# Two-layer transformer with MLA, GQA, differential and memory attention, plus routed experts

A Trainium2 kernel in raw Bass, and a series of changes to it. Each change is traced through the code, then its result is given.

The kernel runs two layers over 256 tokens. Each layer has three gated attention branches and a memory attention; the FFN of the last layer is replaced by eight routed experts worked in one or two rounds. Every engine has its own instruction stream, and only counted semaphores order the streams. SP loads weight tiles into `raw`, ACT and Vector split them into `w_hi` and `w_lo`, and the tensor engine multiplies the parts into PSUM banks, where accumulator groups rotate through banks 4 to 7 by `acc_bank`. The tensor engine announces groups on `s_acc` and `s_used`, and Vector returns banks on `s_acc_free`. Vector orders its own dependent instructions mostly with `link`, with `own_rows`, or through waits on other engines that have already waited for it.

## The inputs

The reference program's inputs, by name, type and shape:

~~~text
x: float32 [1, 256, 1024]
mem: float32 [1, 256, 1024]
mix_pre_g: float32 [2, 1024]
mix_post_g: float32 [2, 1024]
w_in: float32 [2, 1024, 6048]
mla_q_norm_g: float32 [2, 384]
mla_w_q_up: float32 [2, 384, 768]
mla_kv_norm_g: float32 [2, 256]
mla_w_kv_up: float32 [2, 256, 1024]
gqa_q_norm_g: float32 [2, 64]
gqa_k_norm_g: float32 [2, 64]
diff_lambda_q1: float32 [2, 32]
diff_lambda_k1: float32 [2, 32]
diff_lambda_q2: float32 [2, 32]
diff_lambda_k2: float32 [2, 32]
diff_subln_g: float32 [2, 64]
w_branch: float32 [2, 3, 512, 1024]
w_out: float32 [2, 1024, 1024]
mem_pre_g: float32 [2, 1024]
mem_post_g: float32 [2, 1024]
mem_norm_g: float32 [2, 1024]
mem_wq: float32 [2, 1024, 1024]
mem_wkv: float32 [2, 1024, 2048]
mem_wo: float32 [2, 1024, 1024]
ffn_pre_g: float32 [2, 1024]
ffn_post_g: float32 [2, 1024]
dense_w_gate: float32 [1, 1024, 2816]
dense_w_up: float32 [1, 1024, 2816]
dense_w_down: float32 [1, 2816, 1024]
moe_w_router: float32 [1, 1024, 8]
moe_b_router: float32 [1, 8]
moe_w_gate: float32 [1, 8, 1024, 2816]
moe_w_up: float32 [1, 8, 1024, 2816]
moe_w_down: float32 [1, 8, 2816, 1024]
~~~

## The kernel

This version passes the check below. Parts that the changes do not touch are left out, as marked.

~~~python
import concourse.bass as bass
from concourse import mybir
from contextlib import ExitStack
D = 1024
SEQ = 256
P = 128
NT = SEQ // P
DEPTH = 2
MEM_LEN = 256
EPS = 1e-6
MLA_H, Q_LORA, KV_LORA, NOPE, ROT, MLA_V = 8, 384, 256, 64, 32, 64
GQA_QH, GQA_KVH, HD = 8, 2, 64
DIFF_H, DQK, DV, DROT = 8, 32, 64, 8
BW = 512
NBR = 3
MEM_H, MEM_HD = 4, 256
F = 2816
NE = 8
QK_MLA = NOPE + ROT
C_ROPE = Q_LORA + KV_LORA
C_GQA = C_ROPE + ROT
N1 = C_GQA + (GQA_QH + 2 * GQA_KVH) * HD
# ... lines 23 to 25 left out
FB = 256
NSTEP = F // FB
LAMBDA_INIT = [0.8 - 0.6 * (2.718281828459045 ** (-0.3 * layer)) for layer in range(DEPTH)]
SG_Q, SG_KV, SG_GQ, SG_GK, SG_SUB, SG_LAM, SG_N = 0, 384, 640, 704, 768, 832, 960
RC_M, RS_M, RC_A, RS_A, RC_P, RS_P, R_N = 0, 16, 32, 64, 96, 100, 104
RAW_SLOTS, UNIT_SLOTS = 6, 4
LOOP_UNITS = 12
# ... lines 33 to 41 left out
class Counts:
    def __init__(self):
        self.unit = 0
        self.done = 0
        self.acc = 0
        self.rdy = 0
        self.acc_hi = 0
        self.pt = 0
# ... lines 50 to 56 left out
def build(nc, A):
    f32, f32r, i32 = mybir.dt.float32, mybir.dt.float32r, mybir.dt.int32
    ACT, ALU, AX = mybir.ActivationFunctionType, mybir.AluOpType, mybir.AxisListType.X
    ctx = ExitStack()
    WIDTHS = unit_widths()
    LAYER_UNITS = len(WIDTHS)
    FFN_UNITS = 6 * NSTEP
# ... lines 64 to 70 left out
    with ctx:
        def sb(name, shape, dt=f32):
            return ctx.enter_context(nc.sbuf_tensor(name, shape, dt))
        def sem(name):
            return ctx.enter_context(nc.semaphore(name))
# ... lines 76 to 80 left out
        ZU = sb("ZU", [P, NT, 2048])
# ... lines 82 to 85 left out
        Z = sb("Z", [P, NT, N2])
# ... lines 87 to 89 left out
        PT = sb("PT", [P, 2, 512])
# ... lines 91 to 111 left out
        ps = ctx.enter_context(nc.psum_tensor("ps", [P, 8, 512], f32))
# ... lines 113 to 117 left out
        def small(n, shape_t=True):
            v = Zf[:, 256 + 16 * n:272 + 16 * n]
            return v.rearrange("p (t e) -> p t e", t=2)
        LG, EQ, CC, OH1, OH2, L2, GATE, MASK, RANKM = (small(n) for n in range(9))
        M1, M2, I1, EX, W1, W2 = (Zf[:, 420 + 2 * n:422 + 2 * n] for n in range(6))
        MX, NR = Zf[:, 440:441], Zf[:, 441:442]
# ... lines 124 to 163 left out
        s_tope = sem("top_exp_ready")
        s_rank = sem("ranks_ready")
        s_rounds = sem("rounds_ready")
        s_oh = sem("onehot_ready")
        s_gath = sem("gather_ready")
        s_ohT = sem("onehotT_copied")
        s_gath_hi = sem("gather_hi_copied")
# ... lines 171 to 175 left out
        def acc_bank(a):
            return 4 + a % 4
        def hi_slot(us):
            return us % UNIT_SLOTS
        def raw_of(us):
            t = us // 2
            off = width_of(us - 1) if us % 2 else 0
            return raw[:, t % RAW_SLOTS, off:off + width_of(us)]
        def act_split(act, us, it=0):
# ... lines 185 to 190 left out
        def dve_split(dve, us, it=0):
            w = width_of(us)
            dve.wait_ge(s_hi, it * LOOP_UNITS + (us + 1))
            nc.vector.tensor_tensor(w_lo[:, hi_slot(us), 0:w], raw_of(us),
                                    w_hi[:, hi_slot(us), 0:w].bitcast(f32), ALU.subtract).then_inc(s_lo, 1)
        blk = ctx.enter_context(nc.Block())
        @blk.sync
        def _(sp):
            sp.dma_start(x[:, :, :], A["x"][0].rearrange("(t p) d -> p t d", p=P)).then_inc(s_x, 16)
            n = [0]
            def chunks(W, k0, nk, c0, nc_):
                return W[k0 * P:(k0 + nk) * P, c0:c0 + nc_].rearrange("(k p) n -> p k n", p=P)
            def put(ts, parts, it=0):
                if ts >= RAW_SLOTS:
                    sp.wait_ge(s_lo, it * LOOP_UNITS + 2 * (ts - RAW_SLOTS) + 2)
                slot = ts % RAW_SLOTS
                for off, nk, w, src in parts:
                    dst = raw[:, slot, off:off + nk * w].rearrange("p (k n) -> p k n", k=nk)
                    sp.dma_start(dst, src).then_inc(s_raw[slot], 16)
            def block(W, k_chunks, c0, w):
                for k0 in range(0, k_chunks, 4):
                    nk = min(4, k_chunks - k0)
                    parts = [(0, 2, w, chunks(W, k0, 2, c0, w)),
                             (2 * w, nk - 2, w, chunks(W, k0 + 2, nk - 2, c0, w))]
                    put(n[0], parts)
                    n[0] += 1
# ... lines 217 to 231 left out
            def ffn(Wg, Wu, Wd, row_in, row_h, tile0, it0):
                gate_up(Wg, Wu, row_in, 0, tile0, it0)
                with sp.Fori(0, (NSTEP - 1) // 2) as i:
                    it = it0 + i
                    for j in range(2):
                        gate_up(Wg, Wu, row_in, i * (2 * FB) + FB * (j + 1), tile0 + 2 + 3 * j, it)
                        down(Wd, row_h + i * (2 * FB) + FB * j, tile0 + 4 + 3 * j, it)
                down(Wd, row_h + FB * (NSTEP - 1), tile0 + 3 * NSTEP - 1, it0)
# ... lines 240 to 247 left out
                def gated(br):
                    for half in range(2):
                        block(w_in, 8, GATE0 + D * br + 512 * half, 512)
                        block(A["w_branch"][L, br], 4, 512 * half, 512)
# ... lines 252 to 265 left out
            def experts(r):
                with sp.Fori(0, NE // 2) as pr:
                    it = sp.snap(pr * 11 + 11 * (NE // 2) * r)
                    for e in range(2):
                        ffn(Wg, Wu, Wd, pr * (2 * D) + D * e, pr * (2 * F) + F * e, n[0] + 3 * NSTEP * e, it)
            experts(0)
            sp.wait_ge(s_rounds, 1)
# ... lines 273 to 279 left out
        def _(pool):
            GAINS = ["mix_pre_g", "mem_norm_g", "mix_post_g", "mem_pre_g", "mem_post_g", "ffn_pre_g", "ffn_post_g"]
            order = [(g, L) for L in range(DEPTH) for g in GAINS]
            chain, requests, used = [0], [0], [0]
            def load_gain(k):
                g, L = order[k]
                nc.gpsimd.dma_start(gains[:, k % 2, :], A[g][L].partition_broadcast(P)).then_inc(s_gain[k % 2], 16)
# ... lines 287 to 297 left out
            def rsqrt(*parts):
                requests[0] += 1
                pool.wait_ge(s_ssq, requests[0])
                for c0, c1, n in parts:
                    step(nc.gpsimd.tensor_scalar(ms[:, c0:c1], ssq[:, c0:c1], 1.0 / n, EPS, ALU.mult, ALU.add))
                c0, c1 = parts[0][0], parts[-1][1]
                nc.gpsimd.tensor_tensor(rstd[:, c0:c1], ms[:, c0:c1], mhalf[:, c0:c1], ALU.pow).then_inc(s_rstd, 1)
            def norm():
                rsqrt((0, 2, D))
# ... lines 307 to 334 left out
        def _(act):
# ... lines 336 to 347 left out
            def acc_hi(dst):
                c.rdy += 1
                act.wait_ge(s_acc, c.rdy)
                nc.scalar.activation(dst, bank(c.acc, dst), ACT.Copy).then_inc(s_acc_hi, 1)
                c.acc += 1
            def bank(a, dst):
# ... lines 354 to 356 left out
                v = ps[:, acc_bank(a), 0:w]
                return v.rearrange("p (k t) -> p k t", k=dst.shape[1]) if len(dst.shape) == 3 else v
            def pt_copy(dst, scale=1.0):
                act.wait_ge(s_pt, c.pt + 1)
                rows = dst.shape[0]
                src = ps[0:rows, 2 + c.pt % 2, 0:512].rearrange("p (h t) -> p h t", h=2) if len(dst.shape) == 3 \
                    else ps[0:rows, 2 + c.pt % 2, 0:dst.shape[1]]
                nc.scalar.activation(dst, src, ACT.Copy, scale=scale).then_inc(s_pt_copied, 1)
                c.pt += 1
            def attention(n, diff=False):
                pt_of, first = {}, c.sc
                for s in range(n + 1):
                    if s < n:
                        u = c.sc
                        act.wait_ge(s_max, u + 1)
                        if s >= 2 and not diff:
                            act.wait_ge(s_pt, pt_of[s - 2] + 1)
                        if s >= 2 and diff:
                            act.wait_ge(s_comb, c.comb + s - 1)
                        for hh in range(2):
                            ins = nc.scalar.activation(Pr[:, u % 2, 256 * hh:256 * hh + 256],
                                                       ps[:, u % 2, 256 * hh:256 * hh + 256], ACT.Exp,
                                                       bias=nmax[:, u % 4, hh:hh + 1],
                                                       accum_out=sums[:, u % 4, hh:hh + 1])
                        ins.then_inc(s_p, 1)
                        c.sc += 1
                    if s >= 1:
                        pt_of[s - 1] = c.pt
                        v = (first + s - 1) % 2
                        pt_copy(PT[:, v, 0:256] if diff else PT[:, v, :])
                if diff:
                    c.comb += n
            def transposed(hi, k0, widths):
                for w in widths:
                    acc_hi(hi[:, k0:k0 + w, :])
                    k0 += w
            def gated():
                for half in range(2):
                    assert c.acc % 4 == 0
                    advance(c.done + 4)
                    c.done += 6
                    advance(c.done + 2)
                    act.wait_ge(s_used, c.done - 2)
                    if half:
                        act.wait_ge(s_acc_free, c.acc)
                    nc.scalar.activation(E4[:, :, :], ps[:, 4:6, :], ACT.Exp, scale=-1.0).then_inc(s_gexp, 1)
                    c.acc += 4
                    c.gates += 1
                    advance(c.done + 4)
# ... lines 406 to 410 left out
            def skip_attention(n):
                c.acc += n
                c.rdy += n
            def ffn(step0, u0, it0, nt):
                def silu(j, k, it, last):
                    act.wait_ge(s_used, it * LOOP_UNITS + last)
                    if not (step0 + j == 0):
                        act.wait_ge(s_hid, it * 2 + (step0 + j))
                    src = ps[:, 4:6, 0:FB] if nt == 2 else ps[:, 4 + k, 0:FB]
                    dst = sl[:, :].rearrange("p (t n) -> p t n", t=2) if nt == 2 else sl[:, 0:FB]
                    nc.scalar.activation(dst, src, ACT.Silu).then_inc(s_silu, 1)
                def hidT(j, par, it):
                    act.wait_ge(s_hidT, it * 2 + (step0 + j + 1))
                    nc.scalar.activation(hidT_hi[:, :, 0:P * nt],
                                         ps[:, 6 + par, 0:2 * P * nt].rearrange("p (k t) -> p k t", k=2),
                                         ACT.Copy).then_inc(s_hidT_hi, 1)
                for k in (2, 3):
                    act_split(act, u0 + k, it0)
                silu(0, 0, it0, u0 + 4)
                for k in (4, 5):
                    act_split(act, u0 + k, it0)
                with act.Fori(0, (NSTEP - 1) // 2) as i:
                    it = it0 + i
                    for j in range(2):
                        u = u0 + 4 + 6 * j
                        for k in (2, 3):
                            act_split(act, u + k, it)
                        hidT(j, j, it)
                        for k in (4, 5):
                            act_split(act, u + k, it)
                        silu(j + 1, (j + 1) % 2, it, u + 4)
                        for k in (6, 7):
                            act_split(act, u + k, it)
# ... lines 444 to 449 left out
            for L in range(DEPTH):
                transposed(hT_hi, 0, (2, 2, 2, 2))
                linear(3, 4)
                if L == 0:
                    act.wait_ge(s_lamq, 1)
                else:
                    act.wait_ge(s_lamq, 2)
                nc.scalar.activation(lam[:, 2:4], lam[:, 0:2], ACT.Exp).then_inc(s_lame, 1)
# ... lines 458 to 500 left out
                c.done += 4
                advance(c.done + (2 if L == 0 else 0))
                c.acc += 4
                transposed(hT_hi, 0, (2, 2, 2, 2))
                if L == 0:
# ... lines 506 to 508 left out
                    advance(c.done + 4)
            act.wait_ge(s_acc, c.rdy + 1)
            hrow = hT_hi[:, :, :].rearrange("p (t a) b -> p t (a b)", t=NT)
            nc.scalar.activation(hrow, ZU[:, :, 0:D], ACT.Copy).then_inc(s_hrow_hi, 1)
# ... lines 513 to 516 left out
            def gather_hi(e, q):
                act.wait_ge(s_gath, q * 2 + (e + 1))
                nc.scalar.activation(ohT[:, e, :], ps[:, 7, 0:SEQ], ACT.Copy).then_inc(s_ohT, 1)
                nc.scalar.activation(oT_hi[:, :, 0:P],
# ... lines 521 to 527 left out
            with act.Fori(0, nr) as r:
                with act.Fori(0, NE // 2) as pr:
                    q = act.snap(r * (NE // 2) + pr)
                    it = act.snap(q * 11)
                    u0, st = FFN0[1], NSTEP
# ... lines 533 to 543 left out
                    y_hi(1, q)
        @blk.vector
        def _(dve):
            V = nc.vector
            c = Counts()
            def link(ins):
                c.chain += 1
                ins.then_inc(s_chain, 1)
                dve.wait_ge(s_chain, c.chain)
            def advance(limit):
                while c.unit < limit:
                    dve_split(dve, c.unit)
                    c.unit += 1
            def rows_done(ins):
                c.rows += 1
                ins.then_inc(s_rows, 1)
            def transposed(lo, hi, k0, widths):
                for w in widths:
                    dve.wait_ge(s_acc_hi, c.acc_hi + 1)
                    src = ps[:, acc_bank(c.acc), 0:w * SEQ].rearrange("p (k t) -> p k t", k=w)
                    V.tensor_tensor(lo[:, k0:k0 + w, :], src, hi[:, k0:k0 + w, :].bitcast(f32),
                                    ALU.subtract).then_inc(s_acc_free, 1)
                    c.acc += 1
                    c.rdy += 1
                    c.acc_hi += 1
                    k0 += w
            def evac(dst, w):
                V.tensor_copy(dst, ps[:, acc_bank(c.acc), 0:w]).then_inc(s_acc_free, 1)
                c.acc += 1
            def linear(blocks, units, dst, w):
                for b in range(blocks):
                    c.done += units
                    advance(c.done + 4)
                    dve.wait_ge(s_used, c.done)
                    for t in range(NT):
                        evac(dst(b, t), w)
            def own_rows():
                dve.wait_ge(s_acc_free, c.acc)
            def sum_squares(src, parts):
                if c.acc:
                    own_rows()
                last = len(parts) * NT - 1
                n = at = 0
                for c0, c1, s in parts:
                    for t in range(NT):
                        ins = V.tensor_tensor_reduce(out=scratch[:, at:at + c1 - c0], in0=src[:, t, c0:c1],
                                                     in1=src[:, t, c0:c1], scale=1.0, scalar=0.0, op0=ALU.mult,
                                                     op1=ALU.add, accum_out=ssq[:, s + t:s + t + 1])
                        if n == last:
                            ins.then_inc(s_ssq, 1)
                        n += 1
                        at += c1 - c0
                c.norm += 1
                dve.wait_ge(s_rstd, c.norm)
            def wait_gain():
                k = c.gain
                dve.wait_ge(s_gain[k % 2], 16 * (k // 2 + 1))
                c.gain += 1
                return k % 2
            def pre_norm(src, dst):
                sum_squares(src, [(0, D, 0)])
                g = wait_gain()
                for t in range(NT):
                    ins = V.scalar_tensor_tensor(dst[:, t, :], src[:, t, :], rstd[:, t:t + 1], gains[:, g, :],
                                                 ALU.mult, ALU.mult)
                ins.then_inc(s_gain_used, 1)
            def post_norm(done=None):
                sum_squares(S1, [(0, D, 0)])
                g = wait_gain()
                for t in range(NT):
                    ins = V.scalar_tensor_tensor(scratch[:, D * t:D * t + D], S1[:, t, :], rstd[:, t:t + 1],
                                                 gains[:, g, :], ALU.mult, ALU.mult)
                ins.then_inc(s_gain_used, 1)
                dve.wait_ge(s_gain_used, c.gain)
                ins = V.tensor_tensor(x[:, :, :], x[:, :, :], scratch[:, 0:NT * D].rearrange("p (t d) -> p t d", t=NT),
                                      ALU.add)
                if done is None:
                    link(ins)
                else:
                    ins.then_inc(done, 1)
            def rotate(view, dst, cos0, sin0, heads, half):
                n = heads * 2 * half
                own_rows()
                for t in range(NT):
                    v = view(t)
                    a = scratch[:, 0:n].rearrange("p (h a d) -> p h a d", h=heads, a=2)
                    b = scratch[:, n:2 * n].rearrange("p (h a d) -> p h a d", h=heads, a=2)
                    co = rope[:, t, cos0:cos0 + half].unsqueeze(1).unsqueeze(1).broadcast_to([P, heads, 2, half])
                    si = rope[:, t, sin0:sin0 + half].unsqueeze(1).unsqueeze(1).broadcast_to([P, heads, 2, half])
                    V.tensor_tensor(a, v, co, ALU.mult)
                    link(V.tensor_tensor(b, v, si, ALU.mult))
                    d = dst(t)
                    V.tensor_tensor(d[0], a[:, :, 0, :], b[:, :, 1, :], ALU.subtract)
                    ins = V.tensor_tensor(d[1], a[:, :, 1, :], b[:, :, 0, :], ALU.add)
                    if t + 1 < NT:
                        link(ins)
                return ins
            def attention(n, out, hd, diff=False):
                u0 = c.sc
                for s in range(n + 2):
                    if s < n:
                        u = u0 + s
                        dve.wait_ge(s_sc, u + 1)
                        V.tensor_reduce(nmax[:, u % 4, :], ps[:, u % 2, :].rearrange("p (h k) -> p h k", h=2), AX,
                                        ALU.max, negate=True).then_inc(s_max, 1)
                    if 1 <= s <= n:
                        u = u0 + s - 1
                        dve.wait_ge(s_p, u + 1)
                        link(V.reciprocal(rsum[:, u % 4, :], sums[:, u % 4, :]))
                        if diff:
                            link(V.tensor_tensor(rsum[:, u % 4, 1:2], rsum[:, u % 4, 1:2], nlam[:, :], ALU.mult))
                            if s >= 3:
                                dve.wait_ge(s_pt, c.pt + s - 2)
                            link(V.tensor_scalar(Ad[:, u % 2, :], Pr[:, u % 2, 256:512], rsum[:, u % 4, 1:2], None,
                                                 ALU.mult))
                            V.scalar_tensor_tensor(Ad[:, u % 2, :], Pr[:, u % 2, 0:256], rsum[:, u % 4, 0:1],
                                                   Ad[:, u % 2, :], ALU.mult, ALU.add).then_inc(s_comb, 1)
                    if s >= 2:
                        u = u0 + s - 2
                        c.rdy += 1
                        dve.wait_ge(s_acc, c.rdy)
                        dst = out(s - 2)
                        if diff:
                            V.tensor_copy(dst, ps[:, acc_bank(c.acc), 0:hd]).then_inc(s_acc_free, 1)
                        else:
                            src = ps[:, acc_bank(c.acc), 0:2 * hd].rearrange("p (h d) -> p h d", h=2)
                            V.tensor_tensor(dst, src, rsum[:, u % 4, :].unsqueeze(2).broadcast_to([P, 2, hd]),
                                            ALU.mult).then_inc(s_acc_free, 1)
                        c.acc += 1
                c.sc += n
                c.pt += n
            def gated(br):
                for half in range(2):
                    advance(c.done + 4)
                    c.done += 6
                    advance(c.done + 2)
                    dve.wait_ge(s_gexp, c.gates + 1)
                    link(V.tensor_scalar(E4[:, :, :], E4[:, :, :], 1.0, None, ALU.add))
                    link(V.reciprocal(E4[:, :, :], E4[:, :, :]))
                    advance(c.done + 4)
                    dve.wait_ge(s_used, c.done)
                    m = S1[:, :, 512 * half:512 * half + 512]
                    if br == 0:
                        V.tensor_tensor(m, E4[:, :, :], ps[:, 6:8, :], ALU.mult).then_inc(s_acc_free, 4)
                    else:
                        link(V.tensor_tensor(E4[:, :, :], E4[:, :, :], ps[:, 6:8, :], ALU.mult))
                        V.tensor_tensor(m, m, E4[:, :, :], ALU.add).then_inc(s_acc_free, 4)
                    c.acc += 4
                    c.gates += 1
            def ffn(step0, u0, it0, nt, between=None):
                def hidden(j, k, it):
                    dve.wait_ge(s_silu, it * 2 + (step0 + j + 1))
                    if not (step0 + j == 0):
                        dve.wait_ge(s_hidT, it * 2 + (step0 + j))
                    up = ps[:, 4:6, FB:2 * FB] if nt == 2 else ps[:, 4 + k, FB:2 * FB]
                    a = sl[:, :].rearrange("p (t n) -> p t n", t=2) if nt == 2 else sl[:, 0:FB]
                    h = hid[:, :].rearrange("p (t n) -> p t n", t=2) if nt == 2 else hid[:, 0:FB]
                    V.tensor_tensor(h, a, up, ALU.mult).then_inc(s_hid, 1)
                for k in (2, 3):
                    dve_split(dve, u0 + k, it0)
                hidden(0, 0, it0)
                if between is not None:
                    between()
                for k in (4, 5):
                    dve_split(dve, u0 + k, it0)
                with dve.Fori(0, (NSTEP - 1) // 2) as i:
                    it = it0 + i
                    for j in range(2):
                        u = u0 + 4 + 6 * j
                        for k in (2, 3):
                            dve_split(dve, u + k, it)
                        hidT(step0, j, j, it, nt)
                        for k in (4, 5):
                            dve_split(dve, u + k, it)
                        hidden(j + 1, (j + 1) % 2, it)
                        for k in (6, 7):
                            dve_split(dve, u + k, it)
            def hidT(step0, j, par, it, nt):
                dve.wait_ge(s_hidT_hi, it * 2 + (step0 + j + 1))
                V.tensor_tensor(hidT_lo[:, :, 0:P * nt],
                                ps[:, 6 + par, 0:2 * P * nt].rearrange("p (k t) -> p k t", k=2),
                                hidT_hi[:, :, 0:P * nt].bitcast(f32), ALU.subtract).then_inc(s_hidT_lo, 1)
            dve.wait_ge(s_x, 16)
            for L in range(DEPTH):
# ... lines 728 to 744 left out
                for t in range(NT):
                    for c0, c1, s, g in ((0, Q_LORA, 0, SG_Q), (Q_LORA, C_ROPE, 2, SG_KV)):
                        ins = V.scalar_tensor_tensor(Z[:, t, c0:c1], Z[:, t, c0:c1], rstd[:, s + t:s + t + 1],
                                                     sg[:, g:g + c1 - c0], ALU.mult, ALU.mult)
                rows_done(ins)
                transposed(oT_lo, oT_hi, 0, (1, 1, 1, 2))
                linear(2, 2, lambda b, t: ZU[:, t, Q_LORA * b:Q_LORA * b + Q_LORA], Q_LORA)
                KF = ZU[:, :, 768:1536].rearrange("p t (h d) -> p t h d", d=QK_MLA)
                VM = ZU[:, :, 1536:2048]
# ... lines 754 to 758 left out
                    kv = ps[:, acc_bank(c.acc), :].rearrange("p (h a d) -> p h a d", h=4, a=2)
                    V.tensor_copy(KF[:, t, 4 * hf:4 * hf + 4, 0:NOPE], kv[:, :, 0, :])
                    V.tensor_copy(VM[:, t, 256 * hf:256 * hf + 256].rearrange("p (h d) -> p h d", h=4),
                                  kv[:, :, 1, :]).then_inc(s_acc_free, 1)
                    c.acc += 1
                Q = ZU[:, :, 0:768].rearrange("p t (h d) -> p t h d", d=QK_MLA)
                link(rotate(lambda t: Q[:, t, :, NOPE:].rearrange("p h (a d) -> p h a d", a=2),
                       lambda t: (Q[:, t, :, NOPE:NOPE + 16], Q[:, t, :, NOPE + 16:]), RC_M, RS_M, MLA_H, 16))
                KR = Z[:, :, C_ROPE:C_ROPE + ROT]
                link(rotate(lambda t: KR[:, t, :].rearrange("p (h a d) -> p h a d", h=1, a=2),
                       lambda t: (KR[:, t, 0:16].unsqueeze(1), KR[:, t, 16:32].unsqueeze(1)), RC_M, RS_M, 1, 16))
                for t in range(NT):
                    ins = V.tensor_copy(KF[:, t, :, NOPE:], KR[:, t, :].unsqueeze(1).broadcast_to([P, MLA_H, ROT]))
                rows_done(ins)
                O = ZU[:, :, 0:BW]
                def out_pair(n):
                    return O[:, n % 2, P * (n // 2):P * (n // 2) + P].rearrange("p (h d) -> p h d", h=2)
                c.pt += 8
                attention(8, out_pair, HD)
                QKH = GQA_QH + GQA_KVH
                G = Z[:, :, C_GQA:C_GQA + QKH * HD]
                transposed(oT_lo, oT_hi, 0, (2, 2))
                gated(0)
                own_rows()
                for t in range(NT):
                    sq = scratch[:, QKH * HD * t:QKH * HD * (t + 1)]
                    link(V.tensor_tensor(sq, G[:, t, :], G[:, t, :], ALU.mult))
                    ins = V.tensor_reduce(ssq[:, QKH * t:QKH * t + QKH],
                                          sq.rearrange("p (h d) -> p h d", d=HD), AX, ALU.add)
                ins.then_inc(s_ssq, 1)
                c.norm += 1
                dve.wait_ge(s_rstd, c.norm)
                for t in range(NT):
                    v = G[:, t, :].rearrange("p (h d) -> p h d", d=HD)
                    link(V.tensor_tensor(v, v, rstd[:, QKH * t:QKH * t + QKH].unsqueeze(2).broadcast_to([P, QKH, HD]),
                                         ALU.mult))
                    V.tensor_tensor(v[:, 0:GQA_QH, :], v[:, 0:GQA_QH, :],
                                    sg[:, SG_GQ:SG_GQ + HD].unsqueeze(1).broadcast_to([P, GQA_QH, HD]), ALU.mult)
                    link(V.tensor_tensor(v[:, GQA_QH:, :], v[:, GQA_QH:, :],
                                         sg[:, SG_GK:SG_GK + HD].unsqueeze(1).broadcast_to([P, GQA_KVH, HD]), ALU.mult))
                G4 = G.rearrange("p t (h a d) -> p t h a d", a=2, d=HD // 2)
                rows_done(rotate(lambda t: G4[:, t], lambda t: (G4[:, t, :, 0, :], G4[:, t, :, 1, :]), RC_A, RS_A,
                                 QKH, HD // 2))
                c.pt += 5
                attention(8, out_pair, HD)
                transposed(oT_lo, oT_hi, 0, (1, 1, 1, 1))
                gated(1)
                linear(3, 4, lambda b, t: Z[:, t, W2C * b:W2C * b + W2C], W2C)
                R = Z[:, :, 0:1024].rearrange("p t (h d) -> p t h d", d=DQK)
                rows_done(rotate(lambda t: R[:, t, :, 0:DROT].rearrange("p h (a d) -> p h a d", a=2),
                                 lambda t: (R[:, t, :, 0:4], R[:, t, :, 4:8]), RC_P, RS_P, 32, 4))
                for g in range(2):
                    c.pt += 8
                    attention(8, lambda n: O[:, n % 2, HD * (4 * g + n // 2):HD * (4 * g + n // 2) + HD], HD, diff=True)
                own_rows()
                for t in range(NT):
                    sq = scratch[:, BW * t:BW * t + BW]
                    link(V.tensor_tensor(sq, O[:, t, :], O[:, t, :], ALU.mult))
                    ins = V.tensor_reduce(ssq[:, 8 * t:8 * t + 8], sq.rearrange("p (h d) -> p h d", d=DV),
                                          AX, ALU.add)
                ins.then_inc(s_ssq, 1)
                c.norm += 1
                dve.wait_ge(s_rstd, c.norm)
                for t in range(NT):
                    v = O[:, t, :].rearrange("p (h d) -> p h d", d=DV)
                    link(V.tensor_tensor(v, v, rstd[:, 8 * t:8 * t + 8].unsqueeze(2).broadcast_to([P, DIFF_H, DV]),
                                         ALU.mult))
                    link(V.tensor_tensor(v, v, sg[:, SG_SUB:SG_SUB + DV].unsqueeze(1).broadcast_to([P, DIFF_H, DV]),
                                         ALU.mult))
                rows_done(V.tensor_scalar(O, O, 1.0 - LAMBDA_INIT[L], None, ALU.mult))
                transposed(oT_lo, oT_hi, 0, (2, 2))
                gated(2)
                transposed(hT_lo, hT_hi, 0, (2, 2, 2, 2))
                dve.wait_ge(s_mem, 16 * (L + 1))
                MR = ZU[:, :, 1024:2048]
                pre_norm(MR, MR)
                linear(2, 4, lambda b, t: S1[:, t, 512 * b:512 * b + 512], 512)
                transposed(oT_lo, oT_hi, 0, (2, 2, 2, 2))
                post_norm()
                pre_norm(x, ZU[:, :, 0:D])
                linear(4, 4, lambda b, t: (ZU[:, t, 1024 + 512 * b:1536 + 512 * b] if b < 2 else
                                           Z[:, t, 512 * (b - 2):512 * (b - 2) + 512]), 512)
                c.pt += 4
# ... lines 842 to 847 left out
                for b in range(2):
                    c.done += 4
                    advance(c.done + (4 if b == 0 else 2 if L == 0 else 0))
                    dve.wait_ge(s_used, c.done)
                    for t in range(NT):
# ... lines 853 to 867 left out
            def bc(v):
                return v.unsqueeze(2).broadcast_to([P, NT, NE])
            io8 = iota[:, 0:NE].unsqueeze(1).broadcast_to([P, NT, NE])
            def first_max(src, m, onehot):
# ... lines 872 to 876 left out
                link(V.tensor_tensor(onehot, CC, bc(I1), ALU.is_equal))
            dve.wait_ge(s_acc, c.rdy + 1)
            lg = ps[:, acc_bank(c.acc), 0:16].rearrange("p (t e) -> p t e", t=NT)
            link(V.tensor_tensor(LG, lg, brt[:, :].unsqueeze(1).broadcast_to([P, NT, NE]), ALU.add))
# ... lines 881 to 883 left out
            first_max(L2, M2, OH2)
            V.tensor_tensor(W1, M2, M1, ALU.subtract).then_inc(s_topd, 1)
            rows_done(V.tensor_tensor(MASK, OH1, OH2, ALU.add))
            dve.wait_ge(s_hrow_hi, 1)
            V.tensor_tensor(hrow_lo, ZU[:, :, 0:D], hrow_hi.bitcast(f32), ALU.subtract).then_inc(s_hrow, 1)
            dve.wait_ge(s_tope, 1)
            link(V.tensor_scalar(W1, EX, 1.0, None, ALU.add))
            link(V.reciprocal(W1, W1))
            link(V.tensor_tensor(W2, EX, W1, ALU.mult))
            link(V.tensor_tensor(OH1, OH1, bc(W1), ALU.mult))
            link(V.tensor_tensor(OH2, OH2, bc(W2), ALU.mult))
            link(V.tensor_tensor(GATE, OH1, OH2, ALU.add))
            V.memset(S1[:, :, :], 0.0).then_inc(s_added, 1)
            dve.wait_ge(s_rows, c.rows)
            dve.wait_ge(s_acc, c.rdy + 2)
            rk = ps[:, acc_bank(c.acc + 1), 0:16].rearrange("p (t e) -> p t e", t=NT)
            link(V.tensor_scalar(RANKM, MASK, -1000.0, 1000.0, ALU.mult, ALU.add))
            V.tensor_tensor(RANKM, RANKM, rk, ALU.add).then_inc(s_rank, 1)
            link(V.tensor_reduce(MX, ps[:, acc_bank(c.acc + 1), 16:24], AX, ALU.max))
            link(V.tensor_scalar(NR, MX, float(P), 1.0, ALU.is_gt, ALU.add))
            V.tensor_copy(rounds[:, :], NR).then_inc(s_rounds, 1)
            dve.wait_ge(s_rounds, 1)
            nr = dve.value_load(rounds[0:1, 0:1], min_val=1, max_val=2)
            def one_hot(e, q, pr):
                for t in range(NT):
                    ins = V.tensor_scalar(oh[:, t, :], iota[:, :], RANKM[:, t, bass.ds(pr * 2 + e, 1)], None, ALU.is_equal)
                ins.then_inc(s_oh, 1)
            def banks(e):
                return ps[:, 2 * e:2 * e + 2, :].rearrange("p b (k s) -> p (b k) s", k=4)
            def gather_lo(e, q):
                dve.wait_ge(s_gath_hi, q * 2 + (e + 1))
                V.tensor_tensor(oT_lo[:, :, 0:P], banks(e), oT_hi[:, :, 0:P].bitcast(f32),
                                ALU.subtract).then_inc(s_gath_lo, 1)
            def y_lo(e, q):
                dve.wait_ge(s_yhi, q * 2 + (e + 1))
                V.tensor_tensor(oT_lo[:, :, P:2 * P], banks(e), oT_hi[:, :, P:2 * P].bitcast(f32),
                                ALU.subtract).then_inc(s_ylo, 1)
            def add_scattered(e, q, pr):
                for n in range(4):
                    t, hf = n // 2, n % 2
                    dve.wait_ge(s_scat, q * 8 + (4 * e + n + 1))
                    if n == 0:
                        dve.wait_ge(s_added, q * 8 + (4 * e + 1))
                    bk = (2 * e, 2 * e + 1, 6, 7)[n]
                    dst = S1[:, t, 512 * hf:512 * hf + 512]
                    V.scalar_tensor_tensor(dst, ps[:, bk, :], GATE[:, t, bass.ds(pr * 2 + e, 1)], dst,
                                           ALU.mult, ALU.add).then_inc(s_added, 1)
            with dve.Fori(0, nr) as r:
                dve.wait_ge(s_rank, r + 1)
                with dve.Fori(0, NE // 2) as pr:
                    q = dve.snap(r * (NE // 2) + pr)
                    it = dve.snap(q * 11)
                    u0, st = FFN0[1], NSTEP
                    one_hot(0, q, pr)
                    for k in (0, 1):
                        dve_split(dve, u0 + k, it)
                    gather_lo(0, q)
                    one_hot(1, q, pr)
                    ffn(st, u0, it, 1)
                    gather_lo(1, q)
                    hidT(st, NSTEP - 1, 0, it, 1)
                    for k in (0, 1):
                        dve_split(dve, u0 + FFN_UNITS + k, it)
                    y_lo(0, q)
                    ffn(st + NSTEP, u0 + FFN_UNITS, it, 1, between=lambda: add_scattered(0, q, pr))
                    hidT(st + NSTEP, NSTEP - 1, 0, it, 1)
                    y_lo(1, q)
                    add_scattered(1, q, pr)
                V.tensor_scalar(RANKM, RANKM, -float(P), None, ALU.add).then_inc(s_rank, 1)
            dve.wait_ge(s_added, nr * (4 * NE) + 1)
            post_norm(s_final)
        @blk.tensor
        def _(pe):
            T = nc.tensor
            c = Counts()
            def three(out, a_hi, a_lo, b_hi, b_lo, start, stop):
                T.matmul(out, a_hi, b_hi, start=start, stop=False)
                T.matmul(out, a_hi, b_lo, start=False, stop=False)
                return T.matmul(out, a_lo, b_hi, start=False, stop=stop)
            def unit(us, it, nk, w, k0, act, outs, first, last):
                pe.wait_ge(s_lo, it * LOOP_UNITS + (us + 1))
                a_hi, a_lo = act
                for k in range(nk):
                    for a, bk, c0, n in outs:
                        col = k * w + c0
                        b_hi = w_hi[:, hi_slot(us), col:col + n]
                        b_lo = w_lo[:, hi_slot(us), col:col + n]
# ... lines 971 to 973 left out
            def tok(t):
                return lambda src, k: src[:, k, P * t:P * t + P]
# ... lines 976 to 987 left out
            def split_T(src, widths):
                k = 0
                for w in widths:
# ... lines 991 to 996 left out
                    c.acc += 1
                    c.rdy += 1
                    k += w
            def split_ready():
                pe.wait_ge(s_acc_free, c.acc)
# ... lines 1002 to 1010 left out
            def attention(n, scores, values, hd, diff=False):
                u0 = c.sc
                copied = {}
                for s in range(n + 2):
# ... lines 1015 to 1026 left out
                    if 1 <= s <= n:
                        u = u0 + s - 1
                        if diff:
                            c.comb += 1
                            pe.wait_ge(s_comb, c.comb)
                        else:
                            pe.wait_ge(s_p, u + 1)
                        pe.wait_ge(s_pt_copied, c.pt - 1)
                        for m in range(2 if diff else 4):
                            src = Ad if diff else Pr
                            ins = T.transpose(ps[:, 2 + c.pt % 2, P * m:P * m + P], src[:, u % 2, P * m:P * m + P],
                                              ident[:, :])
# ... lines 1039 to 1041 left out
                    if s >= 2:
                        u = u0 + s - 2
                        pe.wait_ge(s_pt_copied, copied[s - 2])
                        claim(1)
                        for hh in range(1 if diff else 2):
                            for kt in range(2):
                                ins = T.matmul(ps[:, acc_bank(c.acc), hd * hh:hd * hh + hd],
# ... lines 1049 to 1051 left out
                        c.acc += 1
                        c.rdy += 1
                c.sc += n
            def gated():
                for half in range(2):
                    block(512, (2, 2, 2, 2), (hT_hi, hT_lo))
                    block(512, (2, 2), (oT_hi, oT_lo))
# ... lines 1059 to 1065 left out
            def gate_up(us, it, step0, j, par, nt, act, half):
                if half == 0 and j > 0:
                    pe.wait_ge(s_hid, it * 2 + (step0 + j - (0 if nt == 2 else 1)))
                outs = [(tok(t), 4 + (t if nt == 2 else par), 0, 512) for t in range(nt)]
                for k in range(2):
                    unit(us + k, it, 2, 512, 4 * half + 2 * k, act, outs, half == 0 and k == 0, half == 1 and k == 1)
# ... lines 1072 to 1096 left out
            def head(base, t, h, stride, width):
                return base[:, t, h * stride:h * stride + width]
            pe.wait_ge(s_const, 80)
            for L in range(DEPTH):
# ... lines 1101 to 1123 left out
                def mla_values(s, hh, kt):
                    c0 = 1536 + MLA_V * (2 * (s // 2) + hh)
                    return ZU[:, kt, c0:c0 + MLA_V]
                attention(8, mla_scores, mla_values, HD)
                pe.wait_ge(s_acc_free, c.acc)
# ... lines 1129 to 1136 left out
                def gqa_values(s, hh, kt):
                    h = 2 * (s // 2) + hh
                    c0 = C_GQA + HD * (GQA_QH + GQA_KVH + h // (GQA_QH // GQA_KVH))
                    return Z[:, kt, c0:c0 + HD]
                attention(8, gqa_scores, gqa_values, HD)
                pe.wait_ge(s_acc_free, c.acc)
# ... lines 1143 to 1148 left out
                for g in range(2):
# ... lines 1150 to 1154 left out
                    def diff_values(s, hh, kt):
                        c0 = 1024 + DV * (4 * g + s // 2)
                        return Z[:, kt, c0:c0 + DV]
                    attention(8, diff_scores, diff_values, DV, diff=True)
                rows_ready()
# ... lines 1160 to 1226 left out
            def gather(e, q):
# ... lines 1228 to 1231 left out
                for k in range(8):
                    out = ps[:, 2 * e + k // 4, P * (k % 4):P * (k % 4) + P]
                    for n in range(4):
                        t, src = n // 2, (rows_hi, rows_lo)[n % 2]
                        ins = T.matmul(out, src[:, t, P * k:P * k + P], oh[:, t, :], start=n == 0, stop=n == 3)
                ins.then_inc(s_gath, 1)
            def scatter(e, q):
                pe.wait_ge(s_ylo, q * 2 + (e + 1))
# ... lines 1240 to 1252 left out
            with pe.Fori(0, nr) as r:
                with pe.Fori(0, NE // 2) as pr:
                    q = pe.snap(r * (NE // 2) + pr)
                    it = pe.snap(q * 11)
                    gather(0, q)
# ... lines 1258 to 1267 left out
_INS = ['x', 'mem', 'mix_pre_g', 'mix_post_g', 'w_in', 'mla_q_norm_g', 'mla_w_q_up', 'mla_kv_norm_g', 'mla_w_kv_up',
# ... lines 1269 to 1285 left out
def constants():
    import numpy as np
    return np.stack([np.eye(P), np.tile(np.arange(P), (P, 1)), np.triu(np.ones((P, P)), 1), np.ones((P, P))]).astype(np.float32)
def kernel(**inputs):
# ... lines 1290 to 1297 left out
    for name, a in named:
        arrays[f"in_{name}_dram"] = a
        aps[name] = nc.dram_tensor(f"in_{name}_dram", a.shape, _mybir.dt.from_np(a.dtype), kind="ExternalInput").ap()
    aps["out"] = nc.dram_tensor("out_0_dram", (1, SEQ, D), _mybir.dt.float32, kind="ExternalOutput").ap()
# ... lines 1302 to 1305 left out
~~~

## The check

Each version is built for the chip and then run in the instruction-level simulator with its race detector on. The run must end, and the outputs must be finite and agree with the reference within bounds. A version can fail by a data race (a PSUM bank conflict among them), a semaphore race, a deadlock, NaN or inf, wrong values, a read of memory that it has not written, or a refusal by the build. The simulator fills memory that was never written with NaN and refuses most reads of bytes that still belong to an earlier tile.

## Change 1, to the kernel above

~~~diff
--- before.py
+++ after.py
@@ -623,7 +623,6 @@
                     ins.then_inc(done, 1)
             def rotate(view, dst, cos0, sin0, heads, half):
                 n = heads * 2 * half
-                own_rows()
                 for t in range(NT):
                     v = view(t)
                     a = scratch[:, 0:n].rearrange("p (h a d) -> p h a d", h=heads, a=2)
@@ -810,7 +809,6 @@
                 for g in range(2):
                     c.pt += 8
                     attention(8, lambda n: O[:, n % 2, HD * (4 * g + n // 2):HD * (4 * g + n // 2) + HD], HD, diff=True)
-                own_rows()
                 for t in range(NT):
                     sq = scratch[:, BW * t:BW * t + BW]
                     link(V.tensor_tensor(sq, O[:, t, :], O[:, t, :], ALU.mult))
@@ -904,7 +902,11 @@
             V.tensor_copy(rounds[:, :], NR).then_inc(s_rounds, 1)
             dve.wait_ge(s_rounds, 1)
             nr = dve.value_load(rounds[0:1, 0:1], min_val=1, max_val=2)
-            def one_hot(e, q, pr):
+            def one_hot(e, q, pr, r):
+                if e == 0:
+                    dve.wait_ge(s_rank, r + 1)
+                else:
+                    dve.wait_ge(s_gath, q * 2 + 1)
                 for t in range(NT):
                     ins = V.tensor_scalar(oh[:, t, :], iota[:, :], RANKM[:, t, bass.ds(pr * 2 + e, 1)], None, ALU.is_equal)
                 ins.then_inc(s_oh, 1)
@@ -934,11 +936,11 @@
                     q = dve.snap(r * (NE // 2) + pr)
                     it = dve.snap(q * 11)
                     u0, st = FFN0[1], NSTEP
-                    one_hot(0, q, pr)
+                    one_hot(0, q, pr, r)
                     for k in (0, 1):
                         dve_split(dve, u0 + k, it)
                     gather_lo(0, q)
-                    one_hot(1, q, pr)
+                    one_hot(1, q, pr, r)
                     ffn(st, u0, it, 1)
                     gather_lo(1, q)
                     hidT(st, NSTEP - 1, 0, it, 1)
~~~

The change removes `own_rows()` from `rotate` and before the squares of `O`, and makes `one_hot` wait on `s_rank` or `s_gath`. Two things are to be checked: whether each `rotate` reads rows of `ZU` and `Z` only after the Vector writes to them have completed, and whether the squares read `O` only after the last copies of `attention` with `diff=True` have landed.

The calls over `KR` and `G4` come straight after a `link`, whose `s_chain` wait covers earlier Vector work. The call over `R` follows `linear(3, 4, ...)` into `Z`. Its blocks are 512 columns wide: `diff_values` reads up to column 1536, and a bank holds 512 values. The copies of `b = 1` raise only `s_acc_free`. After them come four `dve_split` calls, the `s_used` wait and two copies for `b = 2`. The groups of `b = 2` use the other two of the four banks, so that wait proves nothing about `b = 1`. At `t = 0`, `V.tensor_tensor(a, v, co, ALU.mult)` reads 32 heads, past column 512, with the `b = 1` copy unproven: a race in `Z`.

The last copies of `attention` also raise only `s_acc_free`, and no wait stands between the last of them and the squares of `O`. This second fault stands later on Vector's queue.

The Trainium skill's page "VectorE: DVE Perf Modes" reports that one intervening Vector instruction removes such stale reads. By that report a chip would be unharmed; the detector requires a semaphore.

Verdict: it fails with a data race.

Result: the version failed with a data race.

~~~text
RaceCondition: Single-core race (core 0)
READ(Z) without proper synchronization with prior op WRITE(Z) which is DVE instruction #210, but this READ is only synchronized with DVE instructions through #209.
Prior Instruction I-3233 : DVE TensorCopy wait:S[unit_used]>=50 out=[dt.float32@Z_set+512:[[3072, 128], [1, 512]]] in=[dt.float32@ps_set+3072:[[4096, 128], [1, 512]]]  update:S[acc_free]++1
Current Instruction I-3246 : DVE TensorTensor out=[dt.float32@kT_set:[[2048, 128], [1, 256]]] in=[dt.float32@Z_set:[[3072, 128], [32, 32], [1, 8]], dt.float32@rope_set+96:[[208, 128], [0, 32], [0, 2], [1, 4]]] op=AluOpType.mult 
~~~

## Change 2, to the kernel above

~~~diff
--- before.py
+++ after.py
@@ -779,7 +779,6 @@
                 G = Z[:, :, C_GQA:C_GQA + QKH * HD]
                 transposed(oT_lo, oT_hi, 0, (2, 2))
                 gated(0)
-                own_rows()
                 for t in range(NT):
                     sq = scratch[:, QKH * HD * t:QKH * HD * (t + 1)]
                     link(V.tensor_tensor(sq, G[:, t, :], G[:, t, :], ALU.mult))
@@ -904,7 +903,11 @@
             V.tensor_copy(rounds[:, :], NR).then_inc(s_rounds, 1)
             dve.wait_ge(s_rounds, 1)
             nr = dve.value_load(rounds[0:1, 0:1], min_val=1, max_val=2)
-            def one_hot(e, q, pr):
+            def one_hot(e, q, pr, r):
+                if e == 0:
+                    dve.wait_ge(s_rank, r + 1)
+                else:
+                    dve.wait_ge(s_gath, q * 2 + 1)
                 for t in range(NT):
                     ins = V.tensor_scalar(oh[:, t, :], iota[:, :], RANKM[:, t, bass.ds(pr * 2 + e, 1)], None, ALU.is_equal)
                 ins.then_inc(s_oh, 1)
@@ -929,16 +932,15 @@
                     V.scalar_tensor_tensor(dst, ps[:, bk, :], GATE[:, t, bass.ds(pr * 2 + e, 1)], dst,
                                            ALU.mult, ALU.add).then_inc(s_added, 1)
             with dve.Fori(0, nr) as r:
-                dve.wait_ge(s_rank, r + 1)
                 with dve.Fori(0, NE // 2) as pr:
                     q = dve.snap(r * (NE // 2) + pr)
                     it = dve.snap(q * 11)
                     u0, st = FFN0[1], NSTEP
-                    one_hot(0, q, pr)
+                    one_hot(0, q, pr, r)
                     for k in (0, 1):
                         dve_split(dve, u0 + k, it)
                     gather_lo(0, q)
-                    one_hot(1, q, pr)
+                    one_hot(1, q, pr, r)
                     ffn(st, u0, it, 1)
                     gather_lo(1, q)
                     hidT(st, NSTEP - 1, 0, it, 1)
~~~

The change removes `own_rows()` before the squares of `G`, moves the `s_rank` wait into `one_hot(0)`, and adds an `s_gath` wait to `one_hot(1)`. Two things are to be checked: whether the tensor engine can reach `q * 2 + 1` on `s_gath` without anything Vector issues after that wait, and whether all earlier Vector writes to `G` in `Z` are known complete when the squares read it.

`gather` ends in `ins.then_inc(s_gath, 1)`, twice per `q`, so `gather(0, q)` brings the count to `q * 2 + 1`. It opens the tensor engine's body of `pr` and reads `oh` from `one_hot(0, q, pr, r)`, issued earlier. Vector reaches `one_hot(1, q, pr, r)` only past `gather_lo(0, q)`, which waits for `s_gath_hi` at `q * 2 + 1`. ACT's copies for it stand behind `act.wait_ge(s_gath, q * 2 + (e + 1))` with `e = 0`. The new wait therefore asks for a count already reached. The moved `s_rank` wait still precedes the first read of `RANKM` in each round.

`G` is columns 672 to 1311 of `Z`. The normalisation writes columns 0 to 639, and the `rotate` over `KR` writes 640 to 671 inside a `link`. Vector's queue is strict FIFO, so that `s_chain` wait covers every earlier write to `Z`. Afterwards the copies into `KF` write `ZU`, `attention` writes `nmax`, `rsum` and `O` in `ZU`, `transposed` writes `oT_lo`, and `gated(0)` writes `E4`, `S1` and `w_lo`. None of these is `Z`, so the squares read completed rows.

Verdict: it passes the check.

Result: the version passed the check.

## Change 3, to the kernel above

~~~diff
--- before.py
+++ after.py
@@ -810,7 +810,6 @@
                 for g in range(2):
                     c.pt += 8
                     attention(8, lambda n: O[:, n % 2, HD * (4 * g + n // 2):HD * (4 * g + n // 2) + HD], HD, diff=True)
-                own_rows()
                 for t in range(NT):
                     sq = scratch[:, BW * t:BW * t + BW]
                     link(V.tensor_tensor(sq, O[:, t, :], O[:, t, :], ALU.mult))
~~~

The change removes the `own_rows()` call between the two `attention` calls with `diff=True` and the squares of `O`. Two things are to be checked: whether the last `V.tensor_copy` results in `O` are known complete when `V.tensor_tensor` reads `O`, and whether every earlier access to `scratch` has finished before `sq` overwrites it.

In the call with `g = 1`, Vector at `s = 8` issues the combine that raises `s_comb`, then copies group 6 into `O[:, 0, 448:512]`. At `s = 9` it waits on `s_acc` and copies group 7 into `O[:, 1, 448:512]`. Both copies raise only `s_acc_free`. The `s = 9` wait depends on transposes of `Ad` that waited for `s_comb`, so it proves the combine complete, which is the instruction just before the copy of group 6. No later wait follows before the squares. At `t = 0`, `V.tensor_tensor(sq, O[:, t, :], O[:, t, :], ALU.mult)` reads all 512 columns of row 0, so it reads group 6's copy unproven: a race in `ZU`.

Vector's latest earlier use of `scratch` is the `rotate` over `R`. The `link` calls inside `attention` wait for later Vector instructions on a strict FIFO queue, so that use has finished.

The copy of group 7 stands between writer and reader. By the Trainium skill's page "VectorE: DVE Perf Modes", one intervening instruction removes the stale read, so only the detector's rule is broken.

Verdict: it fails with a data race.

Result: the version failed with a data race.

~~~text
RaceCondition: Single-core race (core 0)
READ(ZU) without proper synchronization with prior op WRITE(ZU) which is DVE instruction #320, but this READ is only synchronized with DVE instructions through #319.
Prior Instruction I-3462 : DVE TensorCopy wait:S[acc_ready]>=45 out=[dt.float32@ZU_set+448:[[4096, 128], [1, 64]]] in=[dt.float32@ps_set+2048:[[4096, 128], [1, 64]]]  update:S[acc_free]++1
Current Instruction I-3465 : DVE TensorTensor out=[dt.float32@kT_set:[[2048, 128], [1, 512]]] in=[dt.float32@ZU_set:[[4096, 128], [1, 512]], dt.float32@ZU_set:[[4096, 128], [1, 512]]] op=AluOpType.mult  update:S[dve_chain]++1
~~~

## Change 4, on top of change 2

This one passes the check and is taken as given; later changes start from it.

~~~diff
--- before.py
+++ after.py
@@ -779,6 +779,7 @@
                 G = Z[:, :, C_GQA:C_GQA + QKH * HD]
                 transposed(oT_lo, oT_hi, 0, (2, 2))
                 gated(0)
+                own_rows()
                 for t in range(NT):
                     sq = scratch[:, QKH * HD * t:QKH * HD * (t + 1)]
                     link(V.tensor_tensor(sq, G[:, t, :], G[:, t, :], ALU.mult))
~~~

## Change 5, on top of change 4

~~~diff
--- before.py
+++ after.py
@@ -592,7 +592,6 @@
                         if n == last:
                             ins.then_inc(s_ssq, 1)
                         n += 1
-                        at += c1 - c0
                 c.norm += 1
                 dve.wait_ge(s_rstd, c.norm)
             def wait_gain():
~~~

The change removes the advance of `at` in `sum_squares`, so each `V.tensor_tensor_reduce` there writes its products from column 0 of `scratch`. Two things are to be checked: whether no later instruction needs the products at separate offsets of `scratch`, and whether successive writes to the same columns of `scratch` are ordered as the race detector requires.

Each `V.tensor_tensor_reduce` has two outputs: the products in `scratch` and the sum in `ssq[:, s + t:s + t + 1]`. Of these, Pool's `rsqrt` reads only `ssq`, and `pre_norm` reads `src`, `rstd` and `gains`. `post_norm` refills `scratch` before it reads it. Nothing needs the products of `sum_squares`, so their values may be lost.

`pre_norm` passes `[(0, D, 0)]`, so the inner loop makes `NT` = 2 trips. In the version it starts from, `at` was 0 and then 1024, and the outputs were disjoint. Now both trips write `scratch[:, 0:1024]`. No wait stands between the trips; only the last instruction raises `s_ssq`, and the wait on `s_rstd` comes after the loop. In the first call, where `c.acc` is 0, `own_rows()` is also skipped, and the second write already meets the first one unproven: a race on the memory of `scratch`.

On a chip the overlap would do no harm, since both products are discarded and the sums go to separate columns. The detector still requires the two writes to be ordered.

Verdict: it fails with a data race.

Result: the version failed with a data race.

~~~text
RaceCondition: Single-core race (core 0)
WRITE(kT) without proper synchronization with prior op WRITE(kT) which is DVE instruction #1, but this WRITE is only synchronized with DVE instructions through #0.
Prior Instruction I-2843 : DVE TENSOR_TENSOR_REDUCE wait:S[x_landed]>=16 out=[dt.float32@kT_set:[[2048, 128], [1, 1024]], dt.float32@misc_set:[[112, 128], [1, 1]]] in=[dt.float32@x_set:[[2048, 128], [1, 1024]], dt.float32@x_set:[[2048, 128], [1, 1024]], 0, 1] isa_opcode=174 verify=True op_name=TENSOR_TENSOR_REDUCE rd1_en=True subdim=0 shape=CustomDveShape.TTSS imm2=0.0 row=1 perf_max=0 stateful=False 
[cut]
~~~

## Change 6, on top of change 4

~~~diff
--- before.py
+++ after.py
@@ -564,7 +564,6 @@
                     V.tensor_tensor(lo[:, k0:k0 + w, :], src, hi[:, k0:k0 + w, :].bitcast(f32),
                                     ALU.subtract).then_inc(s_acc_free, 1)
                     c.acc += 1
-                    c.rdy += 1
                     c.acc_hi += 1
                     k0 += w
             def evac(dst, w):
~~~

The change removes the increment of `c.rdy` from Vector's `transposed`, so Vector's later thresholds on `s_acc` no longer count those groups. Two things are to be checked: whether the `s_acc` wait in `attention` still implies that the matmuls into the bank being read have completed, and whether the waits at `c.rdy + 1` and `c.rdy + 2` still cover the matmuls behind `lg` and `rk`.

ACT's `acc_hi` waits for one more `s_acc` per transposed group, and Vector's `transposed` waits for each such copy on `s_acc_hi`. Before the first `attention` of layer 0, four groups of widths `(2, 2, 2, 2)` and four of `(1, 1, 1, 2)` have passed, so `s_acc` is at least 8. Vector's `linear` does not raise `c.rdy`. At `s = 2`, `c.rdy` therefore becomes 1, and `dve.wait_ge(s_acc, c.rdy)` passes at once. Vector's other waits there on other engines, on `s_sc` and `s_p`, count scores and exponentials, not value products. The `V.tensor_tensor` scaled by `rsum` then reads `ps[:, acc_bank(c.acc), 0:2 * hd]` while the value matmuls for `hh` = 0 and 1 may still write that bank.

The waits for `lg` and `rk` are short by every transposed group too. That second fault lies after both layers, so the attention meets its own first.

The Trainium skill's page "PSUM — Partial Sum Buffer" says that such an overlap raises a collision error and can return wrong data, so a chip can be harmed as well.

Verdict: it fails with a data race.

Result: the version failed with a data race.

~~~text
PsumBankConflict: PSUM bank conflict (core 0): DVE READ(ps) and the earlier PE WRITE(ps) both use PSUM bank 6, partitions 0-31, and nothing orders them: the earlier instruction is PE instruction #279 and engine DVE is only synchronized with PE instructions through #272. Two engines may not access one 2048-byte PSUM bank within the same 32-partition quadrant at the same time, reads included and whether or not their bytes overlap (here partitions 0-127 on PE and 0-127 on DVE): the bank is one single-ported RAM per partition and the hardware does not arbitrate. On trn2 the NEFF runs to completion and NRT reports TRAINIUM_NC_ERROR_TYPE_PSUM_COLLISION (NRT_EXEC_COMPLETED_WITH_ERR, code 1004), a colliding read can return corrupted data and a colliding Activation or DVE write is mostly dropped; measured for every pairing of a PE write, an Activation read or write and a DVE read or write in one block, clean across quadrants and across banks. Order the two with a semaphore wait, or put them on different banks. (neuron-cc's scheduler fences such pairs, in a pass concourse does not run; Tile serializes the accesses to each PSUM bank.)
[cut]
~~~
